# A change to a kernel

A Trainium2 kernel in raw Bass. Each change is traced through the code before it is run; then its result is given, and at the end why.

## The inputs

From the reference program:

~~~python
D_MODEL = 1024
BATCH = 1
SEQ = 256
DEPTH = 2
DEC_BATCH = 8
DEC_SEQ = 8
PAST_LEN = 1024
PAGE_SIZE = 128
HEAD_DIM = 64
N_EVEN = (DEPTH + 1) // 2
N_ODD = DEPTH // 2
D_FF = 2816
PLE_DIM = 256
HG_HEADS = 8
HG_DK = 64
HG_DV = 64
HG_CHUNK = 64
NSA_HEADS = 12
NSA_KV = 3
NSA_GROUP = NSA_HEADS // NSA_KV
CMP_BLOCK = 32
CMP_STRIDE = 16
CMP_RATIO = CMP_BLOCK // CMP_STRIDE
SEL_BLOCK = 64
SEL_TOPK = 16
NSA_WINDOW = 512
NSA_QBLOCK = 32
WIN_QBLOCK = 128
FORCE_SCORE = 1e4
DIL_PATTERN = ((128, 1), (512, 4), (2048, 16))
DIL_GROUPS = 3
DIL_HEADS = 4
DIL_QBLOCK = 128
RP_BUCKETS = 32
RP_MAX_DIST = 2048
N_BIAS_HEADS = 12
NEG_POS = -(2 ** 30)
EVEN_WIDTHS = (HG_HEADS * HG_DK, HG_HEADS * HG_DK, HG_HEADS * HG_DV, HG_HEADS * HG_DV,
               NSA_HEADS * HEAD_DIM) + (NSA_KV * HEAD_DIM,) * 6 + (NSA_HEADS * 3,)
EVEN_IN = sum(EVEN_WIDTHS)
EVEN_OUT = HG_HEADS * HG_DV + NSA_HEADS * HEAD_DIM
ODD_WIDTHS = (DIL_GROUPS * DIL_HEADS * HEAD_DIM,) * 3
~~~

The reference program's inputs, by name, type and shape:

~~~text
x_prompt: float32 [1, 256, 1024]
x_sample: float32 [8, 8, 1024]
p_prompt: float32 [2, 1, 256, 256]
p_sample: float32 [2, 8, 8, 256]
state_hgrn: float32 [1, 8, 8, 64, 64]
cache_nsa_cmp_kv: float32 [1, 80, 128, 2, 3, 64]
cache_nsa_slc_kv: float32 [1, 80, 128, 2, 3, 64]
state_nsa_win_kv: float32 [1, 8, 512, 2, 3, 64]
state_dil_kv_0: float32 [1, 8, 128, 2, 4, 64]
state_dil_kv_1: float32 [1, 8, 512, 2, 4, 64]
state_dil_kv_2: float32 [1, 8, 1024, 2, 4, 64]
page_table: int32 [8, 8]
rel_bias: float32 [32, 12]
norm_ffn1: float32 [2, 1024]
norm_mix: float32 [2, 1024]
norm_ffn2: float32 [2, 1024]
norm_ple: float32 [2, 1024]
w_ffn1_in: float32 [2, 1024, 5632]
w_ffn1_out: float32 [2, 2816, 1024]
w_ffn2_in: float32 [2, 1024, 5632]
w_ffn2_out: float32 [2, 2816, 1024]
w_ple_gate: float32 [2, 1024, 1024]
w_ple_proj: float32 [2, 256, 1024]
w_in_even: float32 [1, 1024, 4004]
w_out_even: float32 [1, 1280, 1024]
hgrn_lb_logits: float32 [2, 512]
hgrn_norm: float32 [1, 64]
nsa_qk_norm: float32 [1, 4, 64]
nsa_cmp_pe: float32 [1, 2, 32, 64]
nsa_cmp_w1: float32 [1, 2, 2048, 64]
nsa_cmp_w2: float32 [1, 2, 64, 64]
w_in_odd: float32 [1, 1024, 2304]
w_out_odd: float32 [1, 256, 1024]
dil_qk_norm: float32 [1, 2, 64]
~~~

## The kernel

This version passes the check below. Parts that the changes do not touch are left out, as marked.

~~~python
import math
from contextlib import ExitStack
import numpy as np
import concourse.bass as bass
from concourse import mybir
F32 = mybir.dt.float32
I32 = mybir.dt.int32
F32R = mybir.dt.float32r
ALU = mybir.AluOpType
ACT = mybir.ActivationFunctionType
AX = mybir.AxisListType
ds = bass.ds
P = 128
MEM = 53200
LIVE = 18544
D = 1024
DT = D // P
# ... lines 18 to 20 left out
TOK = TP + NB * TS
FF = 2816
FT = FF // P
PLE = 256
PAST = 1024
PAGE = 128
PAGES = PAST // PAGE
WIN = 512
HD = 64
# ... lines 30 to 32 left out
SLOT = FT * P
NEG = -1e30
HI_BITS = -4096
# ... lines 36 to 39 left out
LEVELS = (64, 32, 16, 8, 4, 2, 1)
# ... lines 41 to 45 left out
L_S, L_SN, L_WN, L_W, L_C, L_END = 0, 1024, 1088, 1152, 1664, 1728
# ... lines 47 to 50 left out
    def __init__(self, sem, step=1):
        self.sem, self.step, self.seen = sem, step, {}
    def wait(self, eng, n=1):
        self.seen[eng] = self.seen.get(eng, 0) + n
        eng.wait_ge(self.sem, self.step * self.seen[eng])
# ... lines 56 to 61 left out
        self.eng, self.sem, self.n, self.turn = eng, sem, 0, 0
# ... lines 63 to 66 left out
    def settle(self):
        self.eng.wait_ge(self.sem, self.turn + self.n)
# ... lines 69 to 71 left out
        self.turn, self.start, self.per = i * per, self.n, per
    def end(self, turns):
        assert self.n - self.start == self.per, (self.n - self.start, self.per)
        self.turn, self.n = 0, self.start + turns * self.per
# ... lines 76 to 80 left out
def constants():
# ... lines 82 to 84 left out
    half = np.arange(P) // HD
# ... lines 86 to 133 left out
    lo = np.arange(64)[:, None] * 16
# ... lines 135 to 149 left out
def build(nc, dram, out):
    ctx = ExitStack()
    with ctx:
        live = ctx.enter_context(nc.sbuf_tensor("live", [P, LIVE], F32))
        mem = ctx.enter_context(nc.sbuf_tensor("mem", [P, MEM - LIVE], F32))
        MEM_BASE = nc.sbuf_base - 4 * MEM
        place = [0]
# ... lines 157 to 167 left out
        def sig(name, step=1):
            return Signal(ctx.enter_context(nc.semaphore(name)), step)
        h = sb([P, DT, TOK])
        xn = sb([P, DT, TOK])
        ring = sb([P, 2, SLOT])
        proj_w = sb([P, 2, D])
        ple_in = sb([P, 2, TOK])
        gains = sb([P, 8, DT])
# ... lines 176 to 188 left out
        ps = ctx.enter_context(nc.psum_tensor("ps", [P, 8, 512], F32))
        assert place[0] <= LIVE, place[0]
        shared = place[0] = LIVE
        def halves_of(name, shape):
            at = place[0]
            place[0] += math.prod(shape[1:])
            assert place[0] <= MEM
            return nc.alloc_sbuf_tensor_at(name, shape, F32R, offset=MEM_BASE + 4 * at)
# ... lines 197 to 212 stand in the diff
        proj = sb([P, T_EVEN, TOK])
        place[0] = mixers
        mixt = sb([P, 10, TOK])
        pages = mem[S_ROWS:S_ROWS + 1, place[0] - LIVE:place[0] - LIVE + NB * PAGES].bitcast(I32)
# ... lines 217 to 242 left out
        place[0] = setup_at
# ... lines 244 to 251 left out
        place[0] = compress_at
# ... lines 253 to 262 left out
        place[0] = hd_at
# ... lines 264 to 268 left out
        place[0] = raw_at
        raw = [live[:, DT * TOK:DT * TOK + (2 * PAGES + 2) * 384].rearrange("p (k n) -> p k n", n=384),
               sb([P, 2 * PAGES, 384])]
        place[0] = shared
# ... lines 273 to 276 left out
        place[0] = after_compress
# ... lines 278 to 285 left out
        place[0] = branch
# ... lines 287 to 289 left out
        place[0] = shared + 2 * HD
# ... lines 291 to 294 left out
        place[0] = norms_at
# ... lines 296 to 299 left out
        place[0] = shared + WIN + L_W
        lc = sb([S_ROWS, NB, 64])
        gtmp = sb([S_ROWS, 288])
        place[0] = shared + 2592
# ... lines 304 to 306 left out
        place[0] = shared + T_ODD * TOK
# ... lines 308 to 310 left out
        place[0] = shared + T_ODD * TOK
# ... lines 312 to 315 left out
        place[0] = shared + T_ODD * TOK
        d_hot = sb([P, 2, 1344])
        place[0] = mixers
# ... lines 319 to 322 left out
        place[0] = branch
        vto = sb([P, 3, 768])
        dkv += [sb([P, 4608]) for _ in range(3)]
        w_loaded = [sig(f"w_loaded{s}", 16) for s in range(2)]
# ... lines 327 to 340 stand in the diff
        silu_ready = sig("silu_ready")
        chunks = []
        for layer in range(2):
            f = 2 * layer
            chunks += [("fi", f, 22), ("fo", f, 8)]
# ... lines 346 to 355 stand in the diff
        const_loaded = sig("const_loaded", 16)
# ... lines 357 to 369 left out
        odd_added = sig("odd_added")
# ... lines 371 to 376 left out
        toep_ready = sig("bias_tiles_ready")
# ... lines 378 to 394 stand in the diff
                    src = src[k, tiles[j], :, :] if isinstance(j, int) else \
                        src[k, ds(j, 1), :, :].rearrange("a p n -> (a p) n")
                    sp.dma_start(ring[:, slot, 0:w], src).then_inc(w_loaded[slot].sem, 16)
                peeled = m if m < 4 or kind == "even" else 0 if kind == "fo" else 2 if kind == "fi" or after_ffn else 0
# ... lines 399 to 411 left out
            def load_x(t):
# ... lines 413 to 421 stand in the diff
                sp.dma_start(dst[:], dram[name][:]).then_inc(const_loaded.sem, 16)
            for q in range(4):
                sp.dma_start(relb4[32 * q:32 * q + 32, :], dram["rel_bias"][:]).then_inc(const_loaded.sem, 16)
# ... lines 425 to 451 left out
        def act_squares(act, k, t):
            if k == 0:
                act.wait_ge(x_loaded[t].sem, 16 if t else 32)
            elif k == 6:
                act.wait_ge(odd_added.sem, t + 1)
            else:
                act.wait_ge(evac.sem, norm_after[k] - (3 - t) * (1 if k in (2, 4) else 2))
            if t == 0:
                nc.scalar.activation(sq_sum[:], h[:, 0:2, :], ACT.Square).then_inc(sq_ready.sem, 1)
            else:
                if t > 1:
                    act.wait_ge(sq_summed.sem, 3 * k + t - 1)
                nc.scalar.activation(sq_new[:], h[:, 2 * t:2 * t + 2, :], ACT.Square).then_inc(sq_ready.sem, 1)
        def pool_squares(pool, k):
            for t in range(1, 4):
                pool.wait_ge(sq_ready.sem, 4 * k + t + 1)
# ... lines 468 to 477 stand in the diff
            bank = stat_bank(k)
# ... lines 479 to 497 left out
        def dve_rstd(dve, k, chain):
            dve.wait_ge(rt_ready.sem, k + 1)
            chain(nc.vector.reciprocal(rstds[k % 2], rstds[k % 2]))
            if k % 4 == 1:
# ... lines 502 to 577 stand in the diff
            return first["fi", f]
        def pe_split_products(out, slot, c, hi, lo, first_k, last_k):
            wh, wl = w_hi[:, slot, c:c + P], w_lo[:, slot, c:c + P]
            nc.tensor.matmul(out, wh, hi, start=first_k, stop=False)
            nc.tensor.matmul(out, wh, lo, start=False, stop=False)
            return nc.tensor.matmul(out, wl, hi, start=False, stop=last_k)
        def pe_two_tiles(slot, fresh_for=None):
            w = ring[:, slot, 0:2 * D].rearrange("p (a k n) -> p a k n", a=2, k=DT)
            order = [(a, k) for a in range(2) for k in range(DT)] if fresh_for is None else \
                [(a, k) for k in range(DT) for a in range(2)]
            for a, k in order:
                if fresh_for is not None and a == 0:
                    xn_ready.wait(fresh_for)
                last = nc.tensor.matmul(ps[:, 2 * slot + a, 0:TOK], w[:, a, k, :], xn[:, k, :],
                                        start=(k == 0), stop=(k == DT - 1))
            return last
# ... lines 594 to 603 left out
        def pe_stream(pe, n0, m, products):
# ... lines 605 to 616 stand in the diff
        def pe_features(pe, kind, m, k):
# ... lines 618 to 624 stand in the diff
                    pe_stats(pe, k)
# ... lines 626 to 639 stand in the diff
                                             x_lo[:, k, :], k == 0, k == DT - 1)
                last.then_inc(chunk_done.sem, 1)
            def outer(n, j, slot, fresh=False):
                wait_chunk(n, j, slot, True)
                for k in range(FT):
                    if fresh and k in (0, FT - 2, FT - 1):
                        pe.wait_ge(a_split.sem, 22 * f + (k + 1 if k else FT - 2))
                    last = pe_split_products(ps[:, 2 * slot, 0:TOK], slot, P * k, act_hi[:, k, :], act_lo[:, k, :],
                                             k == 0, k == FT - 1)
                last.then_inc(chunk_done.sem, 1)
# ... lines 650 to 656 stand in the diff
            outer(n0 + 22, 22, n0 % 2, True)
            outer(n0 + 23, 23, (n0 + 1) % 2)
            with pe.Fori(0, 3) as i:
                for s in range(2):
# ... lines 661 to 667 stand in the diff
                act.wait_ge(u_scaled.sem, c + 22 * f)
# ... lines 669 to 679 stand in the diff
            for c in (1, 2):
# ... lines 681 to 729 stand in the diff
                n, slot = n0 + 22 + j, (n0 + j) % 2
                out_t = silu_t[:, j % 2, 0:TOK]
                dve.wait_ge(chunk_done.sem, n + 1)
# ... lines 733 to 745 stand in the diff
            k_norm = 4 * layer + 3
# ... lines 747 to 755 stand in the diff
                    for k in range(2):
                        c = (2 * j + a) * P
                        last = nc.tensor.matmul(ps[:, 4 + 2 * slot + a, 0:TOK], proj_w[:, k, c:c + P], ple_in[:, k, :], start=(k == 0), stop=(k == 1))
                last.then_inc(chunk_done.sem, 1)
                if j == 0:
# ... lines 761 to 780 stand in the diff
                g = silu_t[:, slot, :].rearrange("p (a t) -> p a t", a=2)
                b = 4 + 2 * slot
                dve.wait_ge(chunk_done.sem, n + 1)
# ... lines 784 to 786 left out
                chain(nc.vector.tensor_tensor(g, g, ps[:, b:b + 2, 0:TOK], ALU.mult))
# ... lines 788 to 804 stand in the diff
                      5: first["odd", 0], 6: first["fi", 3], 7: first["gate", 1]}
# ... lines 806 to 808 left out
        def pool_setup(pool):
            pool.wait_ge(chunk_done.sem, first["even", 0])
            for dst, name in ((line_hot, "line_hot"), (pc_hot, "pc_hot"), (s_hot, "s_hot"), (pc_mask, "pc_mask"),
                              (s_bias, "s_mask"), (s_biasn, "s_own"), (pc_some, "pc_some"), (pages, "page_table")):
                pool.dma_start(dst, dram[name]).then_inc(setup_loaded.sem, 16)
# ... lines 814 to 908 left out
        STEPS = (0, 128) + LEVELS
# ... lines 910 to 983 left out
        def dve_hgrn_weighted(dve, l, g):
            m, two = STEPS[l], slice(2 * g, 2 * g + 2)
# ... lines 986 to 1000 left out
        def dve_hgrn_turn(dve, turn, chain):
# ... lines 1002 to 1016 left out
            else:
                mask = level[:, LEVELS.index(m), :]
# ... lines 1019 to 1097 left out
        def pe_hgrn_turn(pe, turn):
# ... lines 1099 to 1103 left out
            if turn:
                pe.wait_ge(hg_at.sem, turn)
# ... lines 1106 to 1122 left out
        def pe_hgrn_output(pe, c):
            if c == 0:
                hg_kd.wait(pe)
                pe.wait_ge(evac.sem, first["even_v", 0] + 2)
            if c == 2:
                pe.wait_ge(evac.sem, first["even_v", 0] + 3)
# ... lines 1129 to 1143 left out
        def pe_hgrn_turned(pe):
            pe.wait_ge(evac.sem, first["even_o", 0])
# ... lines 1146 to 1170 left out
        def pe_even_tiles(pe):
# ... lines 1172 to 1178 stand in the diff
                    if j == 0 and a == 0:
                        xn_ready.wait(pe)
                    c = (a * DT + k) * P
                    last = nc.tensor.matmul(ps[:, 2 * slot + a, 0:TOK], ring[:, slot, c:c + P], xn[:, k, :],
                                            start=(k == 0), stop=(k == DT - 1))
                    if k == DT - 1 and (a == 1 or j == 12):
                        last.then_inc(chunk_done.sem, 1)
# ... lines 1186 to 1215 left out
        def pe_values(pe, which, n0, m):
# ... lines 1217 to 1223 stand in the diff
                    for k in range(DT):
                        for c in range(2) if tt == 2 else ():
                            last = nc.tensor.matmul(ps[64 * c:64 * c + 64, 2 * slot + 1, 0:P], xn[:, k, TP:TOK],
                                                    ring[:, slot, k * TP + P * c:k * TP + P * c + P],
                                                    start=(k == 0), stop=(k == DT - 1))
# ... lines 1229 to 1231 left out
                    if tt == 2:
                        last.then_inc(chunk_done.sem, 1)
# ... lines 1234 to 1247 left out
        def act_even(act):
# ... lines 1249 to 1251 left out
            act_compress(act)
# ... lines 1253 to 1259 stand in the diff
        def pool_even(pool):
# ... lines 1261 to 1264 left out
        def dve_two_tiles(dve, n0, m):
            def body(n, slot, turn):
                dve.wait_ge(chunk_done.sem, n + 1)
                nc.vector.tensor_tensor(proj[:, ds(turn(2), 2), :], ps[:, 2 * slot:2 * slot + 2, 0:TOK],
                                        rstds[1].unsqueeze(1).broadcast_to([P, 2, TOK]), ALU.mult).then_inc(evac.sem, 1)
            over_chunks(dve, n0, m, body)
        def dve_values(dve, n0, m, dst, chain, norms):
            for j in range(m):
# ... lines 1273 to 1275 left out
                dve.wait_ge(chunk_done.sem, n + 1)
# ... lines 1277 to 1281 left out
                nc.vector.tensor_scalar(dst[0:64, 2, TP * j + P:TP * j + TP], ps[64:P, 2 * slot + 1, 0:P],
                                        rstd_t[64:P, 2:3], None, ALU.mult).then_inc(evac.sem, 1)
        def dve_even(dve, chain):
            dve_rstd(dve, 1, chain)
            hg_loaded.wait(dve, NHG)
            nc.vector.tensor_tensor(lb[:, 0:4], small[:, 7:11], small[:, 11:15], ALU.subtract).then_inc(hg_lb.sem, 1)
            chunk = 0
            def tiles_up_to(tile):
                nonlocal chunk
                while chunk < 13 and (16 * chunk + 16 <= tile or tile >= 200):
                    n = first["even", 0] + chunk
                    dve.wait_ge(chunk_done.sem, n + 1)
                    slot, t, w = n % 2, 2 * EVEN_ORDER[chunk] if chunk < 12 else 24, 2 if chunk < 12 else 1
                    nc.vector.tensor_tensor(proj[:, t:t + w, :], ps[:, 2 * slot:2 * slot + w, 0:TOK],
                                            rstds[1].unsqueeze(1).broadcast_to([P, w, TOK]), ALU.mult).then_inc(evac.sem, 1)
# ... lines 1297 to 1318 left out
            for j in range(4):
                n = first["even_o", 0] + j
                slot = n % 2
# ... lines 1322 to 1328 stand in the diff
        cm_in, cm_out, cm_sum, cm_pe, cm_peb, cm_hid, cm_k, cm_v, cm_vc, cm_sq, cm_ms, cm_rt, cm_done = (
# ... lines 1330 to 1334 left out
        def sp_save_features(sp):
            sp.wait_ge(hn_done.sem, 10)
            sp.wait_ge(evac.sem, first["even_o", 0])
# ... lines 1338 to 1344 left out
        def sp_compress(sp):
            sp.wait_ge(hg_kd.sem, 1)
            for dst, name in ((w1c, "w1c"), (w2c, "w2c"), (pe_in, "pe_in"), (row_of, "row_of"), (row_head, "row_head"),
                              (same_kv, "same_kv"), (overlap, "overlap"), (block_no, "block_no")):
                sp.dma_start(dst, dram[name]).then_inc(cm_loaded.sem, 16)
        def pool_raw(pool, j):
            if j == 0:
                setup_loaded.wait(pool, NSETUP)
                pool.wait_ge(chunk_done.sem, first["even_o", 0])
# ... lines 1354 to 1362 left out
        def sp_raw(sp, j):
            if j == 0:
                setup_loaded.wait(sp, NSETUP)
                sp.wait_ge(chunk_done.sem, first["even_o", 0])
# ... lines 1367 to 1452 left out
        def act_compress(act):
            act.wait_ge(evac.sem, first["even_o", 0])
            for j in range(6):
                for s2 in range(2):
                    r = 64 * (j % 2)
                    src = proj[r:r + 64, T_CMP + j // 2, 0:TP].rearrange("p (m c s t) -> p m s c t", m=2, s=8, t=2)
                    dst = raw[0][64 * s2:64 * s2 + 64, 2 * PAGES:, 64 * j:64 * j + 64]
# ... lines 1460 to 1959 left out
        def dve_sample(dve, chain):
# ... lines 1961 to 1974 left out
            lo, hi = slice(0, 64), slice(64, P)
# ... lines 1976 to 1980 left out
            for r in (lo, hi):
                two = qb2[r, r.start // 64].rearrange("p b (h e i) -> p e h b i", h=2, e=2)
# ... lines 1983 to 2008 left out
            def logits_s(b):
# ... lines 2010 to 2012 left out
                for r in range(2):
                    dst, bias = (v.rearrange("p (k h n) -> p h k n", h=2, n=64)[:, r] for v in (l[:, L_S:L_S + PAST],
# ... lines 2015 to 2091 left out
        os_q, os_sc, os_lg, os_ex, os_p, os_t0, os_t1, os_p0, os_p1, os_o, os_or, os_ot, os_oc = (
# ... lines 2093 to 2099 left out
        def sp_odd_consts(sp):
            sp.wait_ge(evac.sem, first["fi", 2])
            sp.wait_ge(chunk_done.sem, first["fo", 2] + 8)
            for dst, name in ((d_bias, "d_mask"), (d_biasn, "d_own3"), (d_hot, "d_hot")):
                sp.dma_start(dst, dram[name]).then_inc(od_loaded.sem, 16)
        def sp_odd_late(sp):
            def windows(t):
                for signal, used, c in ((dk_loaded, os_sc, slice(0, D_KEYS)), (dv_loaded, os_o, slice(D_KEYS, 2 * D_KEYS))):
                    if t:
                        sp.wait_ge(used.sem, t)
                    for b in range(4):
                        sp.dma_start(dkv[b][:, c], dram["dil"][4 * t + b, :, c]).then_inc(signal.sem, 16)
# ... lines 2112 to 2119 left out
        def pe_odd(pe):
# ... lines 2121 to 2123 left out
            pe.wait_ge(evac.sem, first["odd_o", 0])
            od_loaded.wait(pe, 3)
            for g, bank, c0 in ((1, 0, 0), (2, 1, 0), (0, 2, 0), (0, 2, 128), (1, 2, 192), (2, 2, 256)):
                c, w = (D_COL[g], D_LEN[g]) if c0 == 0 else (D_COL[3] + 64 * g, 64)
                for q in range(4):
                    for k in range(2):
                        last = nc.tensor.matmul(ps[32 * q:32 * q + 32, bank, c0:c0 + w], rb[:, k, 32 * g:32 * g + 32],
                                                d_hot[:, k, c:c + w], start=(k == 0), stop=(k == 1),
                                                tile_position=(0, 32 * q))
            last.then_inc(od_bt.sem, 1)
# ... lines 2134 to 2140 stand in the diff
                for k in range(2):
                    last = nc.tensor.matmul(ps[:, t, 0:TOK], w[:, k, t * P:t * P + P], mixo[:, k, :],
                                            start=(k == 0), stop=(k == 1))
                if t % 2 and t < DT - 1:
                    last.then_inc(odd_out.sem, 1)
            last.then_inc(chunk_done.sem, 1)
            pe.wait_ge(odd_added.sem, 2)
# ... lines 2148 to 2187 left out
        def act_odd_prompt(act):
# ... lines 2189 to 2193 left out
            def out_copy(t):
# ... lines 2195 to 2197 left out
                nc.scalar.activation(mixo[r, hh // 2, P * a:P * a + P], ps[r, 6 + t % 2, 0:P], ACT.Copy).then_inc(od_oc.sem, 1)
# ... lines 2199 to 2247 left out
        def pe_odd_sample(pe):
            pe.wait_ge(od_oc.sem, len(OTURNS))
            for t in range(2):
# ... lines 2251 to 2273 left out
                if t:
                    pe.wait_ge(os_p1.sem, t)
                    pe.wait_ge(os_oc.sem, t)
# ... lines 2277 to 2299 left out
        def act_odd_sample(act):
            for t in range(2):
# ... lines 2302 to 2306 left out
                for k in range(2):
                    nc.scalar.activation(dpt[:, 4 * k:4 * k + 4, :], ps[:, 4 + k, :].rearrange("p (k n) -> p k n", k=4),
                                         ACT.Copy).then_inc(os_p0.sem, 1)
        def dve_odd_sample(dve, chain):
# ... lines 2311 to 2313 left out
            for t in range(2):
# ... lines 2315 to 2356 left out
                last.then_inc(os_oc.sem, 1)
        def act_odd(act):
            act_roots(act, 5)
            act.wait_ge(evac.sem, first["odd_v", 0])
            act_head_norm(act, "odd", odd_tile)
            act_odd_prompt(act)
            act_odd_sample(act)
# ... lines 2364 to 2370 stand in the diff
            dve_rstd(dve, 5, chain)
# ... lines 2372 to 2378 left out
            for c0, w, bank in ((128, 512, 0), (640, 512, 1), (0, 128, 2)):
                chain(nc.vector.tensor_tensor(d_bias[:, c0:c0 + w], d_bias[:, c0:c0 + w], ps[:, bank, 0:w], ALU.add))
# ... lines 2381 to 2383 left out
                                    .unsqueeze(1).broadcast_to([P, 2, 3, 64]), ALU.add).then_inc(od_bias.sem, 1)
# ... lines 2385 to 2391 stand in the diff
                if j < 3:
                    odd_out.wait(dve)
                else:
# ... lines 2395 to 2405 stand in the diff
            eng.dma_start(out["old_" + name][b].rearrange("(k x) -> k x", k=rows),
                          dram["old_" + name][b, new:].rearrange("(k x) -> k x", k=rows)).then_inc(old_copied.sem, 16)
        def pool_copies(pool, f, copies):
            for b in range(NB):
                pool.wait_ge(chunk_done.sem, first["fi", f] + 3 * b + 1)
# ... lines 2411 to 2425 left out
        def sp_ple(sp, layer):
            if layer:
                sp.wait_ge(evac.sem, first["fi", 2])
            sp.dma_start(proj_w, dram["w_proj"][layer]).then_inc(ple_loaded.sem, 16)
            sp.dma_start(ple_in, dram["ple"][layer]).then_inc(ple_loaded.sem, 16)
        def sp_end(sp):
            for j in range(4):
                sp.wait_ge(evac.sem, total_chunks - 3 + j)
# ... lines 2434 to 2475 left out
def weights(inputs):
# ... lines 2477 to 2483 left out
    fi, fo = [], []
    for layer in range(2):
# ... lines 2486 to 2495 left out
    hq, hf, hi, hg, nq, kc, vc, ks, vs, kw, vw, ng = (e[:, a:b] for a, b in zip(cut[:-1], cut[1:]))
# ... lines 2497 to 2589 left out
def kernel(**inputs):
# ... lines 2591 to 2594 left out
    dram = {k: nc.dram_tensor("in_" + k, v.shape, mybir.dt.from_np(v.dtype), kind="ExternalInput").ap()
# ... lines 2596 to 2604 left out
~~~

## The check

Each version is built for the chip and then run in the instruction-level simulator with its race detector on. The run must end, and the outputs must be finite and agree with the reference within bounds. A version can fail by a data race, a semaphore race, a deadlock, NaN or inf, wrong values, a read of memory that it has not written, or a refusal by the build. The simulator fills memory that was never written with NaN and refuses most reads of bytes that still belong to an earlier tile.

## Change 1, to the kernel above

~~~diff
--- before.py
+++ after.py
@@ -197,16 +197,15 @@
         act_hi = halves_of("act_hi", [P, FT, TOK])
         act_lo = halves_of("act_lo", [P, FT, TOK])
         silu_t = sb([P, 2, 2 * TOK])
-        x_masked = mem[:, place[0] - LIVE:place[0] - LIVE + DT * TOK].rearrange("p (k t) -> p k t", k=DT)
         x_hi = halves_of("x_hi", [P, DT, TOK])
-        x_gained = mem[:, place[0] - LIVE:place[0] - LIVE + DT * TOK].rearrange("p (k t) -> p k t", k=DT)
         x_lo = halves_of("x_lo", [P, DT, TOK])
         w_hi = halves_of("w_hi", [P, 2, SLOT])
-        masked_at = place[0]
         w_lo = halves_of("w_lo", [P, 2, SLOT])
-        w_masked = mem[:, masked_at - LIVE:masked_at - LIVE + 2 * SLOT].rearrange("p (s n) -> p s n", s=2)
         sq_sum = sb([P, 2, TOK])
         sq_new = sb([P, 2, TOK])
+        g_lo = halves_of("g_lo", [P, 4, TOK])
+        place[0] = DT * TOK
+        g_hi = halves_of("g_hi", [P, DT, TOK])
         place[0] = shared + (FT + 4) * TOK
         mixers = place[0]
         place[0] = shared
@@ -327,14 +326,12 @@
         EVEN_ORDER = (2, 3, 0, 1, 4, 5, 6, 7, 8, 9, 10, 11)
         chunk_done = sig("chunk_done")
         evac = sig("evac")
-        w_mask_ready = sig("weights_masked")
         w_hi_ready = sig("weights_hi")
         w_split = sig("weights_split")
-        a_mask_ready = sig("act_masked")
         a_hi_ready = sig("act_hi")
         a_split = sig("act_split")
-        x_gain_ready = sig("x_gained")
-        x_mask_ready = sig("x_masked")
+        w_first_half = sig("first_weights_half_split")
+        w_first_loaded = sig("first_weights_half_loaded", 16)
         x_hi_ready = sig("x_hi")
         x_split = sig("x_split")
         u_scaled = sig("gate_half_scaled")
@@ -346,10 +343,12 @@
             chunks += [("even", 0, 12), ("even_last", 0, 1), ("even_v", 0, 4), ("even_o", 0, 4)] if layer == 0 \
                 else [("odd", 0, 6), ("odd_v", 0, 3), ("odd_o", 0, 1)]
             chunks += [("fi", f + 1, 22), ("fo", f + 1, 8), ("gate", layer, 4)]
-        first, n = {}, 0
+        first, n, split_at, splits = {}, 0, {}, 0
         for kind, k, m in chunks:
             first[kind, k] = n
             n += m
+            split_at[kind, k] = splits
+            splits += m if kind in ("fi", "fo", "gate") else 0
         total_chunks = n
         width = {"fi": 2 * D, "fo": FT * P, "even": 2 * D, "even_last": D, "even_v": 2 * D, "even_o": 20 * P,
                  "odd": 2 * D, "odd_v": 2 * D, "odd_o": 2 * D, "gate": 2 * D}
@@ -378,17 +377,21 @@
         line_dram = nc.dram_tensor("bias_lines", (12, 384), F32, kind="Internal").ap()
         copies_dram = nc.dram_tensor("bias_line_copies", (P, 12 * 384), F32, kind="Internal").ap()
         dve_chain_s = sig("dve_chain").sem
+        def first_half(a, half):
+            return a.rearrange("p (a k n) -> p a k n", a=2, k=DT)[:, :, 4 * half:4 * half + 4, :]
+        def loads_of(n):
+            return 16 * (n // 2 + 1)
         def sp_program(sp):
             def stream(kind, k, done=0):
                 n0, m, w = first[kind, k], dict(((a, b), c) for a, b, c in chunks)[kind, k], width[kind]
                 ffn, after_ffn = kind in ("fi", "fo"), kind in ("even", "odd", "gate")
                 tiles = EVEN_ORDER if kind == "even" else range(m)
                 def load(j, slot, n):
-                    split = (ffn and not (kind == "fi" and isinstance(j, int) and j < 2)) or \
-                        (after_ffn and isinstance(j, int) and j < 2)
+                    late = isinstance(j, int) and j < 2
+                    split = (ffn or kind == "gate") and not (kind == "fi" and late) or after_ffn and late
                     if split:
                         f = k if ffn else {"even": 0, "odd": 2}.get(kind, 2 * k + 1)
-                        sp.wait_ge(w_split.sem, n - 1 - first["fi", f] + 30 * f)
+                        sp.wait_ge(w_split.sem, n - 1 - first["fi", f] + split_at["fi", f])
                     elif not (isinstance(n, int) and n < 2):
                         sp.wait_ge(chunk_done.sem, n - 1)
                     src = dram["w_" + kind]
@@ -413,9 +416,11 @@
                 sp.dma_start(h[:, 2 * t:2 * t + 2, :], dram["x"][:, 2 * t:2 * t + 2, :]).then_inc(x_loaded[t].sem, 16)
             sp.dma_start(gains[:], dram["gains"][:]).then_inc(x_loaded[0].sem, 16)
             load_x(0)
-            sp.dma_start(ring[:, 0, 0:2 * D], dram["w_fi"][0, 0, :, :]).then_inc(w_loaded[0].sem, 16)
-            for t in range(1, 4):
-                load_x(t)
+            for half in range(2):
+                sp.dma_start(first_half(ring[:, 0, 0:2 * D], half), first_half(dram["w_fi"][0, 0, :, :], half))\
+                    .then_inc((w_loaded[0] if half else w_first_loaded).sem, 16)
+                load_x(1 + half)
+            load_x(3)
             sp.dma_start(ring[:, 1, 0:2 * D], dram["w_fi"][0, 1, :, :]).then_inc(w_loaded[1].sem, 16)
             for dst, name in ((ident, "ident"), (ones_d, "ones_d"), (ones_h, "ones_h"),
                               (small, "small"), (p_mask, "p_mask"), (tok_of, "token_of")):
@@ -468,10 +473,14 @@
                 nc.gpsimd.tensor_tensor(sq_sum[:], sq_sum[:], sq_new[:], ALU.add).then_inc(sq_summed.sem, 1)
                 if t < 3:
                     pool.wait_ge(sq_summed.sem, 3 * k + t)
-        def act_x_hi(act, t):
-            x_mask_ready.wait(act)
-            nc.scalar.activation(x_hi[:, 2 * t:2 * t + 2, :], x_masked[:, 2 * t:2 * t + 2, :], ACT.Copy)\
-                .then_inc(x_hi_ready.sem, 1)
+        def act_x_hi(act, k, t, dst=None):
+            if k == 6:
+                act.wait_ge(odd_added.sem, t + 1)
+            elif k:
+                act.wait_ge(evac.sem, norm_after[k] - (3 - t) * (1 if k in (2, 4) else 2))
+            for j in (2 * t, 2 * t + 1):
+                last = nc.scalar.activation((x_hi if dst is None else dst)[:, j, :], h[:, j, :], ACT.Copy, scale=gains[:, k, j:j + 1])
+            last.then_inc(x_hi_ready.sem, 1)
         def stat_bank(k):
             return 5 if k % 4 == 3 else 7
         def act_roots(act, k):
@@ -502,76 +511,64 @@
                 tok_ready.wait(dve)
                 chain(nc.vector.reciprocal(rstd_t[:], rstd_t[:]))
             chain.settle()
-        def dve_x_mask(dve, k, t, chain):
-            for j in (2 * t, 2 * t + 1):
-                chain(nc.vector.tensor_scalar(x_gained[:, j, :], h[:, j, :], gains[:, k, j:j + 1], None, ALU.mult))
-            chain.settle()
-            two = slice(2 * t, 2 * t + 2)
-            nc.vector.tensor_scalar(x_masked[:, two, :].bitcast(I32), x_gained[:, two, :].bitcast(I32), HI_BITS, None,
-                                    ALU.bitwise_and).then_inc(x_mask_ready.sem, 1)
-        def dve_x_lo(dve, t):
+        def dve_x_lo(dve, k, t, hi=None, lo=None):
             x_hi_ready.wait(dve)
-            two = slice(2 * t, 2 * t + 2)
-            nc.vector.tensor_tensor(x_lo[:, two, :], x_gained[:, two, :], x_hi[:, two, :].bitcast(F32), ALU.subtract)\
-                .then_inc(x_split.sem, 1)
+            hi, lo = (x_hi, x_lo[:, 2 * t:2 * t + 2]) if hi is None else (hi, lo)
+            for j in range(2):
+                last = nc.vector.scalar_tensor_tensor(lo[:, j, :], h[:, 2 * t + j, :], gains[:, k, 2 * t + j:2 * t + j + 1],
+                                                      hi[:, 2 * t + j, :].bitcast(F32), ALU.mult, ALU.subtract)
+            last.then_inc(x_split.sem, 1)
+        def gate_lo(layer, t):
+            if t < 2:
+                return g_lo[:, 2 * t:2 * t + 2, :]
+            slot = (first["fo", 2 * layer + 1] + 4 + t) % 2
+            return w_lo[:, slot, 2 * D:2 * D + 2 * TOK].rearrange("p (a t) -> p a t", a=2)
         def dve_x_gain(dve, k, t):
             for j in (2 * t, 2 * t + 1):
                 nc.vector.tensor_scalar(xn[:, j, :], h[:, j, :], gains[:, k, j:j + 1], None, ALU.mult)\
                     .then_inc(xn_ready.sem, 1)
         def dve_start(dve):
-            def mask(t):
-                x_gain_ready.wait(dve)
-                two = slice(2 * t, 2 * t + 2)
-                nc.vector.tensor_scalar(x_masked[:, two, :].bitcast(I32), x_gained[:, two, :].bitcast(I32), HI_BITS, None,
-                                        ALU.bitwise_and).then_inc(x_mask_ready.sem, 1)
-            mask(0)
-            dve_weights_mask(dve, 0, 0, 0, False)
-            dve_x_lo(dve, 0)
-            mask(1)
-            dve_weights_lo(dve, 0, 0, 0)
-            dve_x_lo(dve, 1)
-            mask(2)
-            dve_x_lo(dve, 2)
-            mask(3)
-            dve_x_lo(dve, 3)
-            dve_weights_mask(dve, 0, 1, 1, False)
+            dve_x_lo(dve, 0, 0)
+            for half in range(2):
+                dve.wait_ge(w_first_half.sem, 1 + 2 * half)
+                last = nc.vector.tensor_tensor(first_half(w_lo[:, 0, 0:2 * D], half), first_half(ring[:, 0, 0:2 * D], half),
+                                               first_half(w_hi[:, 0, 0:2 * D], half).bitcast(F32), ALU.subtract)
+                if half:
+                    last.then_inc(w_split.sem, 1)
+                else:
+                    last.then_inc(w_first_half.sem, 1)
+                    dve_x_lo(dve, 0, 1)
+            dve_x_lo(dve, 0, 2)
+            dve_x_lo(dve, 0, 3)
             dve_weights_lo(dve, 0, 1, 1)
         def act_start(act):
             def gained(t):
                 act.wait_ge(x_loaded[t].sem, 16 if t else 32)
-                for j in (2 * t, 2 * t + 1):
-                    last = nc.scalar.activation(x_gained[:, j, :], h[:, j, :], ACT.Copy, scale=gains[:, 0, j:j + 1])
-                last.then_inc(x_gain_ready.sem, 1)
+                act_x_hi(act, 0, t)
+            def half(i):
+                act.wait_ge((w_loaded[0] if i else w_first_loaded).sem, 16)
+                nc.scalar.activation(first_half(w_hi[:, 0, 0:2 * D], i), first_half(ring[:, 0, 0:2 * D], i), ACT.Copy)\
+                    .then_inc(w_first_half.sem, 1)
             gained(0)
-            act_x_hi(act, 0)
-            act_weights_hi(act, 0, 0, 0)
+            half(0)
             gained(1)
+            act.wait_ge(w_first_half.sem, 2)
+            half(1)
+            gained(2)
             act_squares(act, 0, 0)
-            act_x_hi(act, 1)
-            gained(2)
+            gained(3)
             act_squares(act, 0, 1)
-            act_x_hi(act, 2)
-            gained(3)
             act_squares(act, 0, 2)
-            act_x_hi(act, 3)
             act_squares(act, 0, 3)
-            act_weights_hi(act, 0, 1, 1)
-        def ffn_chunk(f, j):
-            return j + first["fi", f], j + 30 * f
-        def dve_weights_mask(dve, f, j, slot, wait_slot=True, w=2 * D, i=0, j0=None):
-            n, g = ffn_chunk(f, j)
-            dve.wait_ge(w_loaded[slot].sem, i * 16 + 16 * ((n0_of(f) + (j if j0 is None else j0)) // 2 + 1))
+            act_weights_hi(act, 0, 1, 1, wait_slot=False)
+        def act_weights_hi(act, f, j, slot, w=2 * D, wait_slot=True, i=0, j0=None):
+            n = j + n0_of(f)
+            act.wait_ge(w_loaded[slot].sem, i * 16 + loads_of(n0_of(f) + (j if j0 is None else j0)))
             if wait_slot:
-                dve.wait_ge(chunk_done.sem, n - 1)
-            nc.vector.tensor_scalar(w_masked[:, slot, 0:w].bitcast(I32), ring[:, slot, 0:w].bitcast(I32), HI_BITS, None,
-                                    ALU.bitwise_and).then_inc(w_mask_ready.sem, 1)
-        def act_weights_hi(act, f, j, slot, w=2 * D):
-            n, g = ffn_chunk(f, j)
-            act.wait_ge(w_mask_ready.sem, g + 1)
-            nc.scalar.activation(w_hi[:, slot, 0:w], w_masked[:, slot, 0:w], ACT.Copy).then_inc(w_hi_ready.sem, 1)
+                act.wait_ge(chunk_done.sem, n - 1)
+            nc.scalar.activation(w_hi[:, slot, 0:w], ring[:, slot, 0:w], ACT.Copy).then_inc(w_hi_ready.sem, 1)
         def dve_weights_lo(dve, f, j, slot, w=2 * D):
-            n, g = ffn_chunk(f, j)
-            dve.wait_ge(w_hi_ready.sem, g + 1)
+            dve.wait_ge(w_hi_ready.sem, j + split_at["fi", f])
             nc.vector.tensor_tensor(w_lo[:, slot, 0:w], ring[:, slot, 0:w], w_hi[:, slot, 0:w].bitcast(F32),
                                     ALU.subtract).then_inc(w_split.sem, 1)
         def n0_of(f):
@@ -605,12 +602,12 @@
             def body(n, slot, turn):
                 s = (slot - n0) % 2
                 if isinstance(n, int):
-                    pe.wait_ge(w_loaded[slot].sem, 16 * (n // 2 + 1))
+                    pe.wait_ge(w_loaded[slot].sem, loads_of(n))
                     if n >= 2:
                         pe.wait_ge(evac.sem, n - 1)
                 else:
                     i2 = n - (n0 + s)
-                    pe.wait_ge(w_loaded[slot].sem, 8 * i2 + 16 * ((n0 + s) // 2 + 1))
+                    pe.wait_ge(w_loaded[slot].sem, 8 * i2 + loads_of(n0 + s))
                     pe.wait_ge(evac.sem, n - 1)
                 products(n, slot).then_inc(chunk_done.sem, 1)
             over_chunks(pe, n0, m, body)
@@ -618,7 +615,7 @@
             n0 = first[kind, 0]
             for j in range(2):
                 n = n0 + j
-                pe.wait_ge(w_loaded[n % 2].sem, 16 * (n // 2 + 1))
+                pe.wait_ge(w_loaded[n % 2].sem, loads_of(n))
                 pe.wait_ge(evac.sem, n - 1)
                 pe_two_tiles(n % 2, None if j else pe).then_inc(chunk_done.sem, 1)
                 if j == 0:
@@ -626,14 +623,19 @@
             pe_stream(pe, n0 + 2, m - 2, lambda n, slot: pe_two_tiles(slot))
         def pe_ffn(pe, f):
             def wait_chunk(n, j, slot, banks):
-                pe.wait_ge(w_split.sem, j + (30 * f + 1))
-                if banks:
+                pe.wait_ge(w_split.sem, j + (split_at["fi", f] + 1))
+                if banks and not (isinstance(n, int) and n < 2):
                     pe.wait_ge(evac.sem, n - 1)
             def inner(n, j, slot, banks=True, fresh=False):
-                wait_chunk(n, j, slot, banks)
+                if banks:
+                    wait_chunk(n, j, slot, banks)
                 order = [(a, k) for k in range(DT) for a in range(2)] if fresh else \
                     [(a, k) for a in range(2) for k in range(DT)]
                 for a, k in order:
+                    if not banks and a == 0 and k == 0:
+                        pe.wait_ge(w_first_half.sem, 2)
+                    if not banks and a == 0 and k == 4:
+                        pe.wait_ge(w_split.sem, 1)
                     if fresh and a == 0 and k % 2 == 0:
                         x_split.wait(pe)
                     last = pe_split_products(ps[:, 2 * slot + a, 0:TOK], slot, P * (DT * a + k), x_hi[:, k, :],
@@ -650,7 +652,7 @@
             n0 = n0_of(f)
             inner(n0, 0, n0 % 2, f > 0, True)
             pe_stats(pe, 2 * f)
-            inner(n0 + 1, 1, (n0 + 1) % 2, f > 0)
+            inner(n0 + 1, 1, (n0 + 1) % 2)
             with pe.Fori(0, 10) as i:
                 for s in range(2):
                     inner(2 * i + (n0 + 2 + s), 2 * i + (2 + s), (n0 + s) % 2)
@@ -661,7 +663,7 @@
                     outer(2 * i + (n0 + 24 + s), 2 * i + (24 + s), (n0 + s) % 2)
         def act_ffn(act, f):
             n0 = n0_of(f)
-            def turn(n, c, s, w=2 * D):
+            def turn(n, c, s, w=2 * D, i=0, c0=None):
                 last_c = isinstance(c, int) and c == FT
                 if isinstance(c, int) and c == 1:
                     act_weights_hi(act, f, c + 1, 1 - s, w)
@@ -669,11 +671,11 @@
                 nc.scalar.activation(silu_t[:, 1 - s, 0:TOK], silu_t[:, 1 - s, 0:TOK], ACT.Silu)\
                     .then_inc(silu_ready.sem, 1)
                 if not (last_c or isinstance(c, int) and c == 1):
-                    act_weights_hi(act, f, c + 1, 1 - s, w)
-                act.wait_ge(a_mask_ready.sem, c + 22 * f)
+                    act_weights_hi(act, f, c + 1, 1 - s, w, True, i, None if c0 is None else c0 + 1)
+                act.wait_ge(evac.sem, n)
                 dst = act_hi[:, c - 1, :] if isinstance(c, int) else \
                     act_hi[:, ds(c - 1, 1), :].rearrange("p a t -> p (a t)")
-                nc.scalar.activation(dst, silu_t[:, 1 - s, 0:TOK], ACT.Copy).then_inc(a_hi_ready.sem, 1)
+                nc.scalar.activation(dst, silu_t[:, 1 - s, TOK:2 * TOK], ACT.Copy).then_inc(a_hi_ready.sem, 1)
                 if last_c:
                     act_weights_hi(act, f, c + 1, 1 - s, w)
             act_roots(act, 2 * f)
@@ -681,49 +683,50 @@
                 turn(n0 + c, c, (n0 + c) % 2)
             with act.Fori(0, 9) as i:
                 for c in (3, 4):
-                    turn(2 * i + (n0 + c), 2 * i + c, (n0 + c) % 2)
+                    turn(2 * i + (n0 + c), 2 * i + c, (n0 + c) % 2, i=i, c0=c)
             for c in (21, 22):
                 turn(n0 + c, c, (n0 + c) % 2, SLOT)
-            for j in range(6):
-                act_weights_hi(act, f, 24 + j, (n0 + j) % 2, SLOT)
+            for j in range(8):
+                if j < 6:
+                    act_weights_hi(act, f, 24 + j, (n0 + j) % 2, SLOT)
+                elif j == 6 and f % 2:
+                    act_weights_hi(act, f, 30, n0 % 2)
                 if j % 2:
+                    if f % 2:
+                        act_x_hi(act, 2 * f + 1, j // 2, g_hi)
                     act_squares(act, 2 * f + 1, j // 2)
-            act_squares(act, 2 * f + 1, 3)
         def dve_ffn(dve, f, chain):
             n0 = n0_of(f)
-            def turn(n, c, s, w=2 * D, i=0, c0=None):
+            def turn(n, c, s, w=2 * D):
                 first_c, last_c = isinstance(c, int) and c == 1, isinstance(c, int) and c == FT
                 b = silu_t[:, 1 - s, :]
                 if first_c:
-                    dve_weights_mask(dve, f, 2, 1 - s, True, w)
                     dve_rstd(dve, 2 * f, chain)
                 dve.wait_ge(chunk_done.sem, n)
                 nc.vector.tensor_tensor(b[:, 0:TOK], ps[:, 2 * (1 - s), 0:TOK], rstds[0], ALU.mult)\
                     .then_inc(u_scaled.sem, 1)
                 if first_c:
                     dve_weights_lo(dve, f, 2, 1 - s, w)
-                elif not last_c:
-                    dve_weights_mask(dve, f, c + 1, 1 - s, True, w, i, None if c0 is None else c0 + 1)
                 dve.wait_ge(silu_ready.sem, c + 22 * f)
                 nc.vector.tensor_tensor(b[:, TOK:2 * TOK], b[:, 0:TOK], ps[:, 2 * (1 - s) + 1, 0:TOK], ALU.mult)\
                     .then_inc(evac.sem, 1)
-                dve.wait_ge(evac.sem, n)
-                nc.vector.tensor_scalar(b[:, 0:TOK].bitcast(I32), b[:, TOK:2 * TOK].bitcast(I32), HI_BITS, None,
-                                        ALU.bitwise_and).then_inc(a_mask_ready.sem, 1)
                 if not (first_c or last_c):
                     dve_weights_lo(dve, f, c + 1, 1 - s, w)
                 dve.wait_ge(a_hi_ready.sem, c + 22 * f)
                 dst = act_lo[:, c - 1, :] if isinstance(c, int) else \
                     act_lo[:, ds(c - 1, 1), :].rearrange("p a t -> p (a t)")
-                nc.vector.tensor_tensor(dst, b[:, TOK:2 * TOK], b[:, 0:TOK], ALU.subtract).then_inc(a_split.sem, 1)
+                dve.wait_ge(evac.sem, n)
+                nc.vector.tensor_tensor(dst, b[:, TOK:2 * TOK], act_hi_of(c).bitcast(F32), ALU.subtract).then_inc(a_split.sem, 1)
                 if last_c:
-                    dve_weights_mask(dve, f, c + 1, 1 - s, True, w)
                     dve_weights_lo(dve, f, c + 1, 1 - s, w)
+            def act_hi_of(c):
+                return act_hi[:, c - 1, :] if isinstance(c, int) else \
+                    act_hi[:, ds(c - 1, 1), :].rearrange("p a t -> p (a t)")
             for c in (1, 2):
                 turn(n0 + c, c, (n0 + c) % 2)
             with dve.Fori(0, 9) as i:
                 for c in (3, 4):
-                    turn(2 * i + (n0 + c), 2 * i + c, (n0 + c) % 2, i=i, c0=c)
+                    turn(2 * i + (n0 + c), 2 * i + c, (n0 + c) % 2)
             for c in (21, 22):
                 turn(n0 + c, c, (n0 + c) % 2, SLOT)
             for j in range(8):
@@ -733,13 +736,18 @@
                 chain(nc.vector.scalar_tensor_tensor(out_t, ps[:, 2 * slot, 0:TOK], 0.5, rstds[0], ALU.mult, ALU.mult))
                 chain.settle()
                 nc.vector.tensor_tensor(h[:, j, :], h[:, j, :], out_t, ALU.add).then_inc(evac.sem, 1)
-                if j < 6:
-                    dve_weights_mask(dve, f, 24 + j, slot, True, SLOT)
-                if j % 2:
+                if j % 2 and f % 2 == 0:
                     dve.wait_ge(evac.sem, n + 1)
                     dve_x_gain(dve, 2 * f + 1, j // 2)
                 if j < 6:
                     dve_weights_lo(dve, f, 24 + j, slot, SLOT)
+                elif j == 6 and f % 2:
+                    dve_gate_x_lo(dve, f // 2, 2)
+                    dve_weights_lo(dve, f, 30, slot)
+                if f % 2 and j in (1, 3, 7):
+                    dve_gate_x_lo(dve, f // 2, j // 2)
+        def dve_gate_x_lo(dve, layer, t):
+            dve_x_lo(dve, 4 * layer + 3, t, g_hi, gate_lo(layer, t))
         def pe_gate(pe, layer):
             ple_loaded.wait(pe, 2)
             n0 = first["gate", layer]
@@ -747,9 +755,14 @@
             for j in range(4):
                 n = n0 + j
                 slot = n % 2
-                pe.wait_ge(w_loaded[slot].sem, 16 * (n // 2 + 1))
+                pe.wait_ge(w_split.sem, split_at["gate", layer] + j + 1)
                 pe.wait_ge(evac.sem, n - 1)
-                pe_two_tiles(slot, pe if j == 0 else None)
+                for a, k in [(a, k) for k in range(DT) for a in range(2)] if j == 0 else \
+                        [(a, k) for a in range(2) for k in range(DT)]:
+                    if j == 0 and a == 0 and k % 2 == 0:
+                        x_split.wait(pe)
+                    pe_split_products(ps[:, 2 * slot + a, 0:TOK], slot, P * (DT * a + k), g_hi[:, k, :],
+                                      gate_lo(layer, k // 2)[:, k % 2, :], k == 0, k == DT - 1)
                 if j == 1:
                     pe.wait_ge(rt_ready.sem, k_norm + 1)
                 for a in range(2):
@@ -761,20 +774,26 @@
                     pe_stats(pe, k_norm)
         def act_gate(act, layer):
             n0 = first["gate", layer]
+            f = 2 * layer + 1
             act_roots(act, 4 * layer + 3)
+            act_weights_hi(act, f, 31, (n0 + 1) % 2)
             for j in range(4):
                 slot = (n0 + j) % 2
                 gate_scaled.wait(act)
                 g = silu_t[:, slot, :].rearrange("p (a t) -> p a t", a=2)
                 nc.scalar.activation(g, g, ACT.Sigmoid).then_inc(gate_ready.sem, 1)
+                if j < 2:
+                    act_weights_hi(act, f, 32 + j, (n0 + j) % 2)
                 if layer == 0:
-                    act_x_hi(act, j)
+                    act_x_hi(act, 4, j)
                     act_squares(act, 4, j)
                     if j >= 2:
                         act_weights_hi(act, 2, j - 2, n0_of(2) % 2 if j == 2 else 1 - n0_of(2) % 2)
         def dve_gate(dve, layer, chain):
             n0 = first["gate", layer]
+            f = 2 * layer + 1
             dve_rstd(dve, 4 * layer + 3, chain)
+            dve_weights_lo(dve, f, 31, (n0 + 1) % 2)
             for j in range(4):
                 n = n0 + j
                 slot = n % 2
@@ -788,17 +807,17 @@
                 chain.settle()
                 t = h[:, 2 * j:2 * j + 2, :]
                 nc.vector.tensor_tensor(t, t, g, ALU.add).then_inc(evac.sem, 1)
+                if j < 2:
+                    dve_weights_lo(dve, f, 32 + j, slot)
                 if layer == 0:
-                    dve_next_x(dve, 4, j, n + 1, chain)
-        def dve_next_x(dve, k, j, added, chain):
+                    dve_next_x(dve, 4, j, n + 1)
+        def dve_next_x(dve, k, j, added):
             f = k // 2
             if added:
                 dve.wait_ge(evac.sem, added)
-            dve_x_mask(dve, k, j, chain)
-            dve_x_lo(dve, j)
+            dve_x_lo(dve, k, j)
             if j >= 2:
                 slot = (n0_of(f) + j - 2) % 2
-                dve_weights_mask(dve, f, j - 2, slot)
                 dve_weights_lo(dve, f, j - 2, slot)
         N_CONST = 10
         norm_after = {1: first["even", 0], 2: first["fi", 1], 3: first["gate", 0], 4: first["fi", 2],
@@ -1172,7 +1191,7 @@
             for j in range(13):
                 n = first["even", 0] + j
                 slot = n % 2
-                pe.wait_ge(w_loaded[slot].sem, 16 * (n // 2 + 1))
+                pe.wait_ge(w_loaded[slot].sem, loads_of(n))
                 pe.wait_ge(evac.sem, n - 1)
                 for a, k in [(a, k) for k in range(DT) for a in range(2)] if j == 0 else \
                         [(a, k) for a in range(2 if j < 12 else 1) for k in range(DT)]:
@@ -1217,7 +1236,7 @@
             for j in range(m):
                 n = n0 + j
                 slot = n % 2
-                pe.wait_ge(w_loaded[slot].sem, 16 * (n // 2 + 1))
+                pe.wait_ge(w_loaded[slot].sem, loads_of(n))
                 pe.wait_ge(evac.sem, n - 1)
                 norms = values_norms(which, j)
                 for tt in range(3):
@@ -1253,7 +1272,7 @@
             act_prompt(act)
             act_sample(act)
             for j in range(4):
-                act_x_hi(act, j)
+                act_x_hi(act, 2, j)
                 act_squares(act, 2, j)
                 if j >= 2:
                     act_weights_hi(act, 1, j - 2, (n0_of(1) + j) % 2)
@@ -1322,7 +1341,7 @@
                 t = h[:, 2 * j:2 * j + 2, :]
                 dve.wait_ge(chunk_done.sem, n + 1)
                 nc.vector.tensor_tensor(t, t, ps[:, 2 * slot:2 * slot + 2, 0:TOK], ALU.add).then_inc(evac.sem, 1)
-                dve_next_x(dve, 2, j, n + 1, chain)
+                dve_next_x(dve, 2, j, n + 1)
         cm_loaded = sig("compress_loaded", 16)
         raw_loaded = [sig(f"raw_loaded{s}", 16) for s in range(2)]
         raw_odd_loaded = [sig(f"raw_odd_loaded{s}", 16) for s in range(2)]
@@ -2134,7 +2153,7 @@
             od_bias.wait(pe)
             pe_odd_prompt(pe)
             pe_odd_sample(pe)
-            pe.wait_ge(w_loaded[first["odd_o", 0] % 2].sem, 16 * (first["odd_o", 0] // 2 + 1))
+            pe.wait_ge(w_loaded[first["odd_o", 0] % 2].sem, loads_of(first["odd_o", 0]))
             pe.wait_ge(os_oc.sem, 2)
             w = ring[:, first["odd_o", 0] % 2, 0:2 * D].rearrange("p (k n) -> p k n", k=2)
             for t in range(DT):
@@ -2364,7 +2383,7 @@
             act.wait_ge(saved.sem, 8 * 16)
             act_weights_hi(act, 3, 0, n0_of(3) % 2)
             for j in range(4):
-                act_x_hi(act, j)
+                act_x_hi(act, 6, j)
                 act_squares(act, 6, j)
             act_weights_hi(act, 3, 1, 1 - n0_of(3) % 2)
         def dve_odd(dve, chain):
@@ -2385,7 +2404,6 @@
             dve_odd_prompt(dve, chain)
             dve_odd_sample(dve, chain)
             dve.wait_ge(saved.sem, 8 * 16)
-            dve_weights_mask(dve, 3, 0, n0_of(3) % 2)
             dve_weights_lo(dve, 3, 0, n0_of(3) % 2)
             n = first["odd_o", 0]
             for j in range(4):
@@ -2395,11 +2413,10 @@
                     dve.wait_ge(chunk_done.sem, n + 1)
                 t = h[:, 2 * j:2 * j + 2, :]
                 nc.vector.tensor_tensor(t, t, ps[:, 2 * j:2 * j + 2, 0:TOK], ALU.add).then_inc(odd_added.sem, 1)
-                dve.wait_ge(odd_added.sem, j + 1)
-                dve_x_mask(dve, 6, j, chain)
-                dve_x_lo(dve, j)
+                if j:
+                    dve_x_lo(dve, 6, j - 1)
             nc.vector.memset(rstd_t[:, 0:1], 0.0).then_inc(evac.sem, 1)
-            dve_weights_mask(dve, 3, 1, 1 - n0_of(3) % 2)
+            dve_x_lo(dve, 6, 3)
             dve_weights_lo(dve, 3, 1, 1 - n0_of(3) % 2)
         def copy_old(eng, name, b, rows):
             new = TS * (384 if name == "win" else 512)
~~~

### Trace

1. Hunks in order.
   - Buffers: x_masked, x_gained and w_masked go. `g_lo` [P,4,TOK] is added at the tail, and `g_hi` [P,8,TOK] is added at word DT*TOK (xn).
   - Semaphores: mask and gain signals go; `w_first_half` and `w_first_loaded` come.
   - `split_at` replaces 30*f. SP load waits change, and chunk 0 loads in two halves.
   - `act_x_hi` now reads h with the gain; `dve_x_lo` is fused; `act_weights_hi` reads ring directly.
   - pe_ffn, act_ffn and dve_ffn are reordered. Gate chunks become split products.
   - Remaining hunks: `loads_of`, and even and odd tails without masks.

2. Space. TP=256 and 64 sample tokens give TOK=320. Words from 18544: act 14080, silu_t 1280, x_hi and x_lo 5120, w_hi and w_lo 11264, sq 1280, g_lo 1280. The end is 52848 against MEM 53200. g_hi covers words 2560 to 5120, which is xn. The build has room.

3. Chunk numbers. fi0 0, fo0 22, even 30, even_last 42, even_v 43, even_o 47, fi1 51, fo1 73, gate0 81, fi2 85, fo2 107, odd 115, odd_v 121, odd_o 124, fi3 125, fo3 147, gate1 155. split_at: fi0 0, fi1 30, gate0 60, fi2 64, fi3 94, gate1 124.

4. SP waits. Gate chunk 83 waits `w_split` >= 83-1-51+30 = 61, which is chunk 81 split, the former tenant of its slot. Even chunk 30 waits 29; odd chunk 115 waits 93, which is chunk 113. All agree. Chunk 0's halves increment `w_first_loaded` and `w_loaded[0]` once each, so slot 0 still has 16 after chunk 0, and `loads_of(0)`=16.

5. Start. ACT half(0) takes `w_first_half` to 1. DVE waits 1 and takes it to 2. ACT waits 2 and half(1) takes it to 3. DVE waits 3 and increments `w_split`. PE waits 2 before k=0 and `w_split` 1 before k=4. Could increments from two engines meet one wait? Each is issued after a wait on the previous value, so no. Chunk 1: PE waits `w_split` 2.

6. w_hi_ready. Chunk 0 no longer increments it, so after index g it reads g. `dve_weights_lo` waits `j + split_at`: index 1 waits 1, fi1 j=0 waits 30, gate0 j=30 waits 60, fi2 j=0 waits 64. All match. w_lo reuse is covered through ACT's `chunk_done >= n - 1`.

7. FFN turns. ACT waits evac n, then reads the second half of silu_t into act_hi. DVE waits `a_hi_ready` and evac n before the subtraction. The next use of that silu_t slot follows the a_hi_ready wait. In the loop (i=0, c=3, f=0), chunk 4 needs w_loaded[0] = 16*(4//2+1) = 48, given by `i * 16 + loads_of(...)` with c0+1=4. Closed.

8. Gate operands. x_hi order on ACT is t=0..3 at j=1,3,5,7; DVE takes t=0 at j=1, t=1 at j=3, t=2 at j=6, t=3 at j=7. Does DVE read h tiles 4 and 5 before its own adds land? ACT waited evac >= 81-2 = 79 before x_hi_ready, and evac 79 is fo j=5, so the chain covers it. gate_lo t=2 lies in slot (73+6)%2=1, words 2048 to 2688; chunk 79 is done by then. t=3 lies in slot 0 after chunk 80. Gate and fi weights are 2048 wide, so they do not touch these words. PE makes four x_split waits for four increments. g_hi over xn is written after the evac waits, when features PE reads are long done.

9. Gate progress. At fo1 j=6 ACT needs chunk 81 loaded (w_split 59, chunk 79) and chunk_done 80; both precede DVE's wait. Index 32 needs chunk 81 done and the load needs w_split 61, already given. No cycle.

10. Waits lost with the masks. `act_weights_hi` formerly waited `w_mask_ready`, so it stood behind the DVE program. It now waits only w_loaded and chunk_done. Even tail: `act_x_hi(act, 2, j)` waits evac >= 48 first, after DVE evacuates chunk 47, so w_hi writes come late enough.

11. Odd tail. ACT runs `act_odd_sample(act)`, `act.wait_ge(saved.sem, 8 * 16)`, then `act_weights_hi(act, 3, 0, n0_of(3) % 2)`. Before, DVE issued the mask for this chunk after `dve_odd_sample`, hence after PE's last os_o work. Now chunk_done >= 124 means only odd_v's last chunk 123, before the prompt and sample attention. The load of chunk 125 is `fi` with j<2, so it too waits chunk_done >= 124 only. ACT's last sample instruction is the t=1 copy into dpt with os_p0, which feeds the value products that os_o counts. Nothing printed makes ACT wait for os_o 2 or os_oc 2.

12. Which bytes? Slot 1 of w_hi begins at 18544+14080+1280+5120+2816 = 41840 and 2048 words are written, to 43888. In the odd layout, `vto` (2304) and three dkv buffers of 4608 start at `branch`. They end at branch+16128 <= 53200, so branch <= 37072 and the dkv buffers begin at or below 39376. With branch not below mixers = 26864, the end is at least 42992. So 41840 onward meets a dkv buffer. Taking D_KEYS as half of 4608, the value half is missed only if the range sits almost exactly in a 2304-word key half.

13. Is that a real conflict? `windows` frees value halves by `used.sem` os_o, so t=1 values are still needed until os_o reaches 2. ACT can write w_hi there right after its dpt copy. The Trainium skill ("Trainium Architecture — The Big Picture") states that engines run in parallel and synchronize only through semaphores. `saved` is the one remaining candidate. Its issuing lines are left out; `windows` waits only for t=1, that is os_o 1, and no printed line ties it to os_o 2.

14. The rest of the odd tail. `dve_x_lo(6, j-1)` gets its order through ACT's odd_added wait. act_x_hi(6,0) waits odd_added 1, after PE's os_oc 2. These close.

15. Rounding on the F32R write replaces the mask. The stored hi is subtracted from the value to give lo, so the pair is consistent either way; a precision loss is a lesser risk.

16. Weighing. Counts, slots and space close. The fault met first is the odd tail: ACT writes w_hi slot 1 with no order against PE's last reads of dkv values, because the removed `w_mask_ready` wait carried that order. The doubt lies in the unseen `saved` and SP lines. The forecast is a data race.

Verdict before the run: it fails with a data race (chance of passing: 33 in 100).

### Result

The version failed with a data race.

~~~text
RaceCondition: Single-core race (core 0)
WRITE(w_hi_53) without proper synchronization with prior op READ(mem) which is PE instruction #7490, but this WRITE is only synchronized with PE instructions through #7484.
Prior Instruction I-7280 :  PE Matmult out=[dt.float32@ps_set+134656:[[4096, 32], [1, 256]]] in=[dt.float32@mem_set+23106:[[34656, 128], [1, 256]], dt.float32@mem_set+5216:[[34656, 128], [1, 32]]] start_tensor_calc=True stop_tensor_calc=False tile_size=(128, 32) tile_position=(0, 32) 
Current Instruction I-9081 : ACT Activation wait:S[chunk_done]>=124 out=[dt.float32r@w_hi_53_set+2816:[[5632, 128], [1, 2048]]] in=[dt.float32@live_set+7936:[[18544, 128], [1, 2048]], 0, 1, 0] func=ActivationFunctionType.Copy  update:S[weights_hi]++1
~~~

## Trying a fix

Steps 11 and 12 found this. ACT I-9081, waiting only `chunk_done`>=124, writes w_hi slot 1 from word 41840; PE read I-7280 covers 18544+23106=41650 to 41906. ACT needs `os_oc` 2, which DVE raises after the last sample output, restoring the removed mask's order.

~~~diff
--- before.py
+++ after.py
@@ -2382,4 +2382,5 @@
             act_odd_sample(act)
             act.wait_ge(saved.sem, 8 * 16)
+            act.wait_ge(os_oc.sem, 2)
             act_weights_hi(act, 3, 0, n0_of(3) % 2)
             for j in range(4):
~~~

DVE raises `os_oc` to 2 at the end of its sample work, after PE's value products, and PE already waits for the same count before odd_o. ACT has finished `act_odd_sample` by then, so the wait adds no cycle, count or space. The even tail already stands behind evac 48. What remains is a fault that this race hid, in fi3 or in gate 1, or the rounding of the F32R splits. Chance of passing: 80 in 100.

The patched version passed the check.

The run confirms that the wait removes the reported race and that no deadlock or second fault follows; the patched version was not run on a chip. The patch cures the fault. It gives up the overlap of this ACT copy with DVE's last sample output. "waiting only `chunk_done`>=124" is false of the program: ACT also waits for `saved` and the slot's load. That `os_oc` follows PE's value products rests partly on left-out lines.

## Why change 1 failed

The Trainium skill ("Trainium Architecture — The Big Picture") gives the rule: engines run in parallel, and only semaphores order them. Before the change, DVE's mask for this chunk, issued after `dve_odd_sample`, came first and held back ACT's write. On a chip the harm could be real too: new weights would replace values while PE still streams them (not run).

The trace in hindsight. Steps 10 to 13 decided it, and steps 10 and 11 hold, as does step 13 but for its "one remaining candidate". That the read is of a `dkv` buffer is inferred from the layout. Step 12 took D_KEYS as 2304, a guess. Steps 11 and 13 rested on left-out sample lines, on the unseen `saved` and on the unseen order of SP's program before the slot's load. Step 13 named `saved` as the one remaining candidate, but the wait for that load was another. The result settles that neither gives an order over that PE read. The rounding risk of step 15 did not show: the patched version passed with that rounding and with the rest of the change untouched.

To carry over. When a copy stops waiting for another engine's mask step, list what that engine had finished or waited for before the mask. Check that the remaining waits still cover the last readers and writers of memory overlaid by the copy's destination.
